# A change to a kernel

A Trainium2 kernel in Tile. Each change is traced through the code before it is run; then its result is given, and at the end why.

## The inputs

From the reference program:

~~~python
D_MODEL = 2048
BATCH = 1
SEQ = 512
DEPTH = 1
CHUNK = 64
HEAD_DIM = 128
N_HEADS_SB = 8
N_HEADS_FOX = 8
W_SB = N_HEADS_SB * HEAD_DIM
W_FOX = N_HEADS_FOX * HEAD_DIM
MIX_WIDTH = W_SB + W_FOX
IN_COLS = 3 * W_SB + 3 * W_FOX + N_HEADS_FOX
D_FF = 4 * D_MODEL
Q_BLOCK = 128
EPS = 1e-6
kernel_name = "hybrid_stickbreaking_fox_block"
_drawn_inputs = setup_inputs
def setup_inputs(seed: int = 0) -> dict:
    key = jax.random.key(seed)
    ks = jax.random.split(key, 12)
    f32 = jnp.float32
    x = jax.random.normal(ks[0], (BATCH, SEQ, D_MODEL), f32)
    g_attn = 1.0 + 0.05 * jax.random.normal(ks[1], (DEPTH, D_MODEL), f32)
    w_in = jax.random.normal(ks[2], (DEPTH, D_MODEL, IN_COLS), f32) * D_MODEL ** -0.5
    b_f = jax.random.uniform(ks[3], (DEPTH, N_HEADS_FOX), f32, 1.0, 4.0)
    g_out_sb = 1.0 + 0.05 * jax.random.normal(ks[4], (DEPTH, W_SB), f32)
    g_out_fox = 1.0 + 0.05 * jax.random.normal(ks[5], (DEPTH, W_FOX), f32)
    w_out = jax.random.normal(ks[6], (DEPTH, MIX_WIDTH, D_MODEL), f32) * MIX_WIDTH ** -0.5
    g_mlp = 1.0 + 0.05 * jax.random.normal(ks[7], (DEPTH, D_MODEL), f32)
    w_up = jax.random.normal(ks[8], (DEPTH, D_MODEL, D_FF), f32) * D_MODEL ** -0.5
    w_down = jax.random.normal(ks[9], (DEPTH, D_FF, D_MODEL), f32) * D_FF ** -0.5
    g_final = 1.0 + 0.05 * jax.random.normal(ks[10], (D_MODEL,), f32)
    return {"x": x, "g_attn": g_attn, "w_in": w_in, "b_f": b_f,
            "g_out_sb": g_out_sb, "g_out_fox": g_out_fox, "w_out": w_out,
            "g_mlp": g_mlp, "w_up": w_up, "w_down": w_down, "g_final": g_final}
def setup_inputs(seed=0):
    import zlib
    import numpy as np
    out = dict(_drawn_inputs(seed))
    spreads = {}
    factors = {}
    for name, (base, spread) in spreads.items():
        noise = np.random.default_rng([zlib.crc32(name.encode()), seed]).standard_normal(out[name].shape)
        drawn = base * np.exp(spread * noise) if base else spread * noise
        out[name] = __import__('jax').numpy.asarray(drawn.astype(out[name].dtype))
    for name, factor in factors.items():
        out[name] = (out[name] * factor).astype(out[name].dtype)
    return out
~~~

## The kernel

This version passes the check below. Parts that the changes do not touch are left out, as marked.

~~~python
from contextlib import ExitStack
import concourse.bass as bass
import concourse.tile as tile
from concourse import mybir
from concourse._compat import with_exitstack
from concourse.masks import make_identity
F32 = mybir.dt.float32
F32R = mybir.dt.float32r
AF = mybir.ActivationFunctionType
ALU = mybir.AluOpType
PSUM = bass.MemoryType.PSUM
P = 128
NT = 512
TB = NT // P
D = 2048
KC = D // P
NH = 8
DFF = 4 * D
EPS = 1e-6
SCALE = P ** -0.5
NEG = -1.0e30
WSB = NH * P
O1 = 6 * WSB
NU = DFF // P // 2
HEAD_AT = [33, 62, 96, 134, 163, 195, 230, 265, 294, 327, 362, 395.5, 419, 444, 468, 495]
TURN, WEIGH, SUM, VALUES_END = 22, 6, 7, 503
LEFT_AT = {1: 5, 6: 6, 2: 4, 5: 7, 3: 3, 7: 5, 4: 3}
OFF_Q = [896, 1024, 512, 0]
OFF_T = [0, 512, 1024, 896]
@with_exitstack
def block_kernel(ctx, tc, x, g_attn, w_in, b_f, g_out_sb, g_out_fox, w_out, g_mlp, w_up, w_down, g_final, y):
# ... lines 32 to 36 left out
    cp = ctx.enter_context(tc.tile_pool(name="const", bufs=1))
    wp = ctx.enter_context(tc.tile_pool(name="w", bufs=3))
    cp.tile([P, 96], F32, name="pad0")
    pad = ctx.enter_context(tc.tile_pool(name="pad", bufs=1, side="right"))
    pad.tile([P, 120], F32, name="pad2")
    up_cm = tc.tile_pool(name="u", bufs=1, side="right")
    up = up_cm.__enter__()
    dp = ctx.enter_context(tc.tile_pool(name="dp", bufs=1, space=bass.MemoryType.DRAM))
    acc_cm = tc.tile_pool(name="acc", bufs=4, space=PSUM)
    acc = acc_cm.__enter__()
    lows, casts, loads, scaled = [None], [None], [None], []
    def split(hi, lo, src, scale=None):
        if scale is None:
            ins = casts[0] = act.copy(hi, src)
            lows[0] = dve.tensor_tensor(lo, src, hi.bitcast(F32), op=ALU.subtract)
        else:
            ins = act.mul(hi, src, scale)
            scaled[:] = ins, dve.scalar_tensor_tensor(lo, src, scale, hi.bitcast(F32), op0=ALU.mult, op1=ALU.subtract)
        return ins
    more_parts, turn = [], [0]
    def hi_lo(n):
        turn[0] += 1
        i = turn[0] % (3 + len(more_parts))
        if i >= 3:
            return [w[:, :n] for w in more_parts[i - 3]()]
        return [wp.tile([P, 2 * NT], F32R, tag=f"w{c}", name=f"w{c}")[:, :n] for c in "hl"]
    def load_w(src, a, b):
        raw = wp.tile([P, a, b], F32, tag="wraw", name="wraw")
        src = src if isinstance(src, list) else [src]
        for i, r in enumerate(src):
            n = b // len(src)
            loads[0] = sp.dma_start(raw[:, :, i * n:(i + 1) * n], r)
# ... lines 69 to 75 left out
    def mm3(out, sh, sl, mh, ml, first, last):
        pe.matmul(out, sh, mh, start=first, stop=False, skip_group_check=True)
        pe.matmul(out, sh, ml, start=False, stop=False, skip_group_check=True)
        pe.matmul(out, sl, mh, start=False, stop=last, skip_group_check=True)
    def rsqrt(out, v, a, b):
        act.activation(a, v, AF.Ln)
        act.activation(a, a, AF.Exp, scale=-0.5)
        dve.scalar_tensor_tensor(b, a, -0.5, v, op0=ALU.mult, op1=ALU.mult)
        dve.tensor_tensor(b, b, a, op=ALU.mult)
        dve.scalar_tensor_tensor(out, b, 1.5, a, op0=ALU.add, op1=ALU.mult)
    def row_rstd(ss, name):
        v = cp.tile([P, TB], F32, name=name + "v")
        dve.tensor_reduce(v, ss, axis=mybir.AxisListType.X, op=ALU.add)
        dve.tensor_scalar(v, v, 1.0 / D, EPS, op0=ALU.mult, op1=ALU.add)
        a = cp.tile([P, TB], F32, name=name + "a")
        b = cp.tile([P, TB], F32, name=name + "b")
        rsqrt(v, v, a, b)
        return v
    def along_free(trp, r, wide):
        for t in range(TB):
            dve.tensor_copy(wide[:, t * P:(t + 1) * P], r[:, t:t + 1].to_broadcast([P, P]))
        ps = trp.tile([P, NT], F32, tag="tr", name="trb")
        for t in range(TB):
            pe.transpose(ps[:, t * P:(t + 1) * P], wide[:, t * P:(t + 1) * P], ident)
        return ps
    def u_tile(c):
        return tuple(up.tile([P, NT], F32R, tag=f"u{p}{c}", name=f"u{p}") for p in "hl")
    ident = cp.tile([P, P], F32, name="ident")
    make_identity(nc, ident)
    g_rows = cp.tile([KC, P], F32, name="g_rows")
    act.dma_start(g_rows, g_attn[0].rearrange("(h p) -> h p", p=P))
    act.preload_act_table_set("natural_log_exp_and_others")
    g_in = cp.tile([P, KC], F32, name="g_in")
    g_rest = cp.tile([P, KC + 2 * NH], F32, name="g_rest")
    g_up, g_sb, g_fx = g_rest[:, :KC], g_rest[:, KC:KC + NH], g_rest[:, KC + NH:]
    bf = cp.tile([P, NH], F32, name="bf")
    cp.tile([P, 16], F32, name="pad1")
    ss1 = cp.tile([P, TB, 4], F32, name="ss1")[:, :, :2]
    ss2 = cp.tile([P, TB, 4], F32, name="ss2")
    ss3 = cp.tile([P, TB, 4], F32, name="ss3")
    mixp_cm = tc.tile_pool(name="mix", bufs=1, side="right")
    mixp = mixp_cm.__enter__()
    X = [mixp.tile([P, 2 * TB, NT], F32, tag=f"x{i}", name="x") for i in range(2)]
    md = [dp.tile([P, NT], F32, name=f"md{h}") for h in range(2 * NH)]
    cd = dp.tile([NH, NT], F32, name="cd")
    td = [dp.tile([P, 3, KC // 2, P], F32, name=f"td{u}") for u in range(NU)]
    up_rows = w_up.rearrange("(a i p) f -> i p a f", i=2, p=P)
    early = [u for u in range(NU) if u % 8 not in (2, 5, 7)]
    tw = [[dp.tile([P, 4, 2, NT], F32, name=f"tw{c}{j}") for j in range(4)] for c in range(2)]
    order = [NH + h for h in (6, 7, 0, 1, 2, 3, 4, 5)] + list(range(NH))
    def out_rows(half, j, n):
        e = order[NH * half + 2 * j]
        return w_out[e * P:(e + 2) * P, n * NT:(n + 1) * NT].rearrange("(a p) c -> p a c", p=P)
# ... lines 129 to 131 left out
    def load_unit(k):
        kind, at_ = units[k]
        if kind == "up":
            r = mixp.tile([P, 3, KC // 2, P], F32, tag=f"x{k % 2}", name="sums")
            for j, (i, c) in enumerate(((0, 2 * at_), (0, 2 * at_ + 1), (1, 2 * at_ + 1))):
                sp.dma_start(r[:, j], up_rows[i][:, :, c * P:(c + 1) * P])
        else:
            c, j = at_
            r = mixp.tile([P, 4, 2, NT], F32, tag=f"x{k % 2}", name="wsums")
            for b, (half, n) in enumerate(((0, 2 * c), (0, 2 * c + 1), (1, 2 * c + 1), (1, 2 * c))):
                sp.dma_start(r[:, b], out_rows(half, j, n))
        raws[k] = r
    drops, raws, waiting = [0], {}, []
    def drip(low, load):
        drops[0] += 1
        with tc.issue_after(load.ins):
            if drops[0] == 2:
                load_unit(0)
                load_unit(1)
            if waiting and waiting[0][0] <= drops[0]:
                load_unit(waiting.pop(0)[1])
        i, j = divmod(drops[0] - 6, 3)
# ... lines 154 to 157 left out
        b11, b12, b22 = (r[:, b] for b in range(3))
        with tc.issue_after(low.ins):
            dve.tensor_tensor(b11, b12, b11, op=ALU.subtract)
            dve.tensor_tensor(b12, b22, b12, op=ALU.subtract)
# ... lines 162 to 167 left out
    hp_cm = tc.tile_pool(name="hp", bufs=1)
    hp = hp_cm.__enter__()
    FP, LT = {}, {}
    with tc.tile_pool(name="att", bufs=1, side="right") as at:
        utri = at.tile([P, P], F32R, name="utri")
        onesr = at.tile([P, P], F32R, name="onesr")
        hH = hp.tile([P, KC, NT], F32R, name="hH")
        hL = hp.tile([P, KC, NT], F32R, name="hL")
        xq = x.rearrange("(t p) c -> p t c", p=P)
        def transpose_x(k, trp):
            c, i = divmod(k, 4)
            ps = trp.tile([P, NT], F32, tag="tr", name="tr")
            for t in range(TB):
                pe.transpose(ps[:, t * P:(t + 1) * P], X[c // 2][:, c % 2 * TB + t, i * P:(i + 1) * P], ident)
            return split(hH[:, k, :], hL[:, k, :], ps, g_in[:, k:k + 1])
        def accumulate_v(c0, m, steps, prepare=None, more=None):
            per = NT // m
            banks = [acc.tile([P, NT], F32, tag="acc", name="accv") for _ in range(2 if more is not None else TB // per)]
            if more is not None:
                banks += [more.tile([P, NT], F32, tag="more", name="accm") for _ in range(2)]
            ps = [banks[t // per][:, t % per * m:(t % per + 1) * m] for t in range(TB)]
            k1, held = 0, []
            for j, step in enumerate(steps):
                k0, k1 = k1, k1 + step
                if prepare is not None:
# ... lines 193 to 195 left out
                if prepare is None:
                    drip(lows[0], loads[0])
                held += [(k0 + i, w[i]) for i in range(step)]
                if prepare is None and j == len(steps) - 2:
                    continue
                for t in range(TB):
                    ts = slice(t * P, (t + 1) * P)
                    for k, wk in held:
                        mm3(ps[t], hH[:, k, ts], hL[:, k, ts], *wk, k == 0 and t % per == 0, k == KC - 1)
                    yield len(held) * 3 * (m / 2400 + 0.0133)
                held = []
            return ps
        def all_of(steps):
            while True:
                try:
                    next(steps)
                except StopIteration as e:
                    return e.value
        spares, raw_turn = [], [0]
        def out_piece(p, c, j):
            src = out_rows(p > 1, j, 2 * c + (p == 3)) if p < 4 else tw[c][j][:, {5: 0, 7: 1, 6: 2, 4: 3}[p]]
            raw_turn[0] += 1
            i = raw_turn[0] % (3 + len(spares))
            raw = wp.tile([P, 2, NT], F32, tag="wraw", name="wraw") if i < 3 else spares[i - 3]()
            loads[0] = sp.dma_start(raw, src)
            hi, lo = (wp.tile([P, 2, NT], F32R, tag=f"w{q}", name=f"w{q}") for q in "hl")
            split(hi, lo, raw)
            return hi, lo
        def left_tile(p, pool_):
            LT[p] = tuple(pool_.tile([P, NH, 2 * P], F32R, tag=f"f{q}{LEFT_AT[p]}", name=f"a{q}{p}") for q in "hl")
        def left(p, j, k=1):
            m0, m1 = late["mixed"]
            ks = slice(2 * j, 2 * (j + k))
            a11, a21, a12, a22 = (m[:, ks, i:i + 2 * P] for m in (m0, m1) for i in (0, 2 * P))
            s = late["s"][j] if p in (5, 6, 3) else None
            if p == 5:
                dve.tensor_tensor(s, a21, a22, op=ALU.add)
            if p == 6:
                dve.tensor_tensor(s, s, a11, op=ALU.subtract)
            if p == 7:
                dve.tensor_tensor(a21, a11, a21, op=ALU.subtract)
            if p == 3:
                dve.tensor_tensor(a12, a12, s, op=ALU.subtract)
            if p == 1 and j < 2:
                out = [at.tile([P, 2, 2 * P], F32R, tag=f"a{q}{j}", name=f"a{q}1") for q in "hl"]
                late[1, j] = out
            else:
                out = [LT[p][q][:, ks] for q in range(2)]
            split(*out, {1: a11, 2: a12, 5: s, 6: s, 3: a12, 7: a21, 4: a22}[p])
        def out_product(ps, p, c, js, start, stop, pieces={}):
            for j in js:
                hi, lo = pieces[j] if j in pieces else out_piece(p, c, j)
                for t in range(2):
                    ts = slice(t * P, (t + 1) * P)
                    for i in range(2):
                        k = 2 * j + i
                        ah, al = (w[:, i, ts] for w in late[1, j]) if (1, j) in late and p == 1 else (w[:, k, ts] for w in LT[p])
                        mm3(ps[t], ah, al, hi[:, i], lo[:, i], start and k == 0, stop and k == NH - 1)
                yield 12 * 0.2267
        def take_v(ps, pairs=1):
            vs = [tuple(at.tile([P, TB, 2 * P], F32R, tag=f"v{c}", name=f"v{c}", bufs=3) for c in "hl") for _ in range(pairs)]
            for t in range(TB):
                for i, (vh, vl) in enumerate(vs):
                    split(vh[:, t, :], vl[:, t, :], ps[t][:, i * 2 * P:(i + 1) * 2 * P], r1[:, t:t + 1])
            return vs
        def project_q(c0, c, rb, at_):
            ps = acc.tile([P, NT], F32, tag="acc", name="accq")
            step = 8
            for k0 in range(0, KC, step):
                w = load_w(w_in[k0 * P:(k0 + step) * P, c0:c0 + P].rearrange("(a p) c -> p a c", p=P), step, P)
                drip(lows[0], loads[0])
                for i in range(step):
                    k = k0 + i
# ... lines 269 to 271 left out
            f = at.tile([P, NT], F32, tag="uh4", name="qf")
# ... lines 273 to 276 left out
        def wide(name, dt=F32):
            return at.tile([P, 1280], dt, tag=name, name=name)
        def scores(q, k):
            s = atp.tile([P, 1536], F32, tag="s", name="s")
            for i in (3, 2, 0, 1):
                n = (i + 1) * P
                qs = slice(i * P, (i + 1) * P)
                mm3(s[:, OFF_Q[i]:OFF_Q[i] + n], q[0][:, qs], q[1][:, qs], k[0][:, :n], k[1][:, :n], i != 0, True)
            return s[:, :1280]
        def rows(w):
            return [w[:, OFF_Q[i]:OFF_Q[i] + (i + 1) * P] for i in range(TB)]
        def causal(w, op, fill):
            for d, n in ((w[:, P:1280].rearrange("p (a b) -> p a b", b=384)[:, :, 256:], 3), (w[:, 896:1024], 1)):
                pool.affine_select(out=d, in_=d, compare_op=op, fill=fill, base=0,
                                   pattern=[[0, n], [-1, P]] if n > 1 else [[-1, P]], channel_multiplier=1)
        def weigh(h, hc, w, gv, here):
            pt = atp.tile([P, 1536], F32, tag="s", name="pt")
# ... lines 294 to 302 left out
            o = atp.tile([P, NT], F32, tag="o", name="o")
# ... lines 304 to 307 left out
            os_ = at.tile([P, NT], F32, tag="ul4", name="os")
            ra = at.tile([P, NT], F32, tag="uh5", name="ra")
# ... lines 310 to 316 left out
            q = atp.tile([P, NT], F32, tag="o", name="ssq")
# ... lines 318 to 343 left out
        def bias_of(h):
            cb = at.tile([P, NT], F32, tag="cb", name="cb", bufs=2)
            sp.dma_start(cb, cd[h:h + 1, :].to_broadcast([P, NT]))
            return cb
        def attend_fox(h, hc, here):
            cb = CB[hc]
            s = scores(U[hc, 0], U[hc, 1])
            w = wide("w")
            for i, r in enumerate(rows(s)):
                dve.scalar_tensor_tensor(rows(w)[i], r, cq[:, i, h:h + 1], cb[:, :(i + 1) * P], op0=ALU.add, op1=ALU.subtract)
            causal(w, ALU.is_ge, NEG)
            ml = at.tile([P, P], F32, tag="ml", name="ml")
            mx, l = ml[:, :TB], ml[:, 16:16 + TB]
            for i, r in enumerate(rows(w)):
                dve.tensor_reduce(mx[:, i:i + 1], r, axis=mybir.AxisListType.X, op=ALU.max)
            dve.tensor_scalar(mx, mx, -1.0, None, op0=ALU.mult)
            for i, r in enumerate(rows(w)):
                act.activation(r, r, AF.Exp, bias=mx[:, i:i + 1], accum_out=l[:, i:i + 1])
            dve.reciprocal(l, l)
            for i, r in enumerate(rows(w)):
                dve.tensor_scalar(r, r, l[:, i:i + 1], None, op0=ALU.mult)
            yield
            yield from weigh(NH + h, hc, w, g_fx[:, h:h + 1], here)
        o0 = 3 * WSB
        late = {}
        def v_columns(h):
            return 2 * WSB + h * P if h < NH else o0 + 2 * WSB + (h - NH) * P
        with tc.tile_pool(name="tr0", bufs=2, space=PSUM) as trp:
            def columns(out, v, n):
                ps = trp.tile([P, NT], F32, tag="tr", name="trg")
                pe.transpose(ps[:, :n], v, ident[:n, :n])
                dve.tensor_copy(out, ps[:, :n])
            def column_vectors(out, *rows):
                n = sum(r.shape[0] for r in rows)
                v = at.tile([n, P], F32, tag="rows", name="rows")
                i = 0
                for r in rows:
                    act.dma_start(v[i:i + r.shape[0], :], r)
                    i += r.shape[0]
                columns(out, v, n)
            X_AT = {0: 1, 1: 1, 2: 2, 4: 2, 6: 2, 8: 4, 12: 4}
            def prepare(k, step):
# ... lines 386 to 390 left out
                for j in range(k, k + step):
                    last = transpose_x(j, trp)
                    if j >= KC // 2:
                        for t in range(TB):
                            for c in (0, 2):
                                if j == (KC // 2 + t if c == 0 else KC - 1):
                                    with tc.issue_after(last.ins):
                                        junk = wide("ph")[:, :2 * NT].rearrange("p (a b) -> p a b", a=2)
                                        act.activation(junk, X[c // 2].rearrange("p (c t) n -> p c t n", t=TB)[:, :, t, :], AF.Square,
# ... lines 400 to 404 left out
            eps = at.tile([P, 1], F32, name="eps")
            pool.memset(eps, EPS)
            r1 = row_rstd(ss1, "r1")
            psr = along_free(trp, r1, at.tile([P, NT], F32, tag="uh4", name="rw"))
            rb = at.tile([P, NT], F32, name="rb")
            rbq = at.tile([P, NT], F32, name="rbq")
            act.copy(rb, psr)
            act.mul(rbq, psr, SCALE)
            s = at.tile([P, P], F32, tag="uh5", name="tri")
# ... lines 414 to 416 left out
            one = at.tile([P, P], F32, tag="ul5", name="one")
            pool.memset(one, 1.0)
            dve.tensor_copy(onesr, one)
        with tc.tile_pool(name="attp", bufs=1, space=PSUM) as atp:
            fl = at.tile([P, TB, NH], F32, name="fl")
            cq = at.tile([P, TB, NH], F32, name="cq")
            lf = at.tile([P, TB, 2 * NH], F32R, name="lf")
            fe = at.tile([P, TB, NH], F32, name="fe")
            for t in range(TB):
                dve.scalar_tensor_tensor(fl[:, t, :], ps[t][:, 2 * P:], r1[:, t:t + 1], bf, op0=ALU.mult, op1=ALU.add)
            V = dict(enumerate(take_v(ps)))
# ... lines 428 to 432 left out
            cps = atp.tile([P, TB, 2 * NH], F32, tag="o", name="cps")
            for t in range(TB):
                for i in range(t + 1):
                    pe.matmul(cps[:, t, :], utri if i == t else onesr, lf[:, i, :], start=(t == 0 and i == 0),
                              stop=(i == t), skip_group_check=True)
            act.copy(cq, cps[:, :, :NH])
            dve.tensor_tensor(cq, cq, cps[:, :, NH:], op=ALU.add)
            def turn_bias():
                cT = atp.tile([P, NT], F32, tag="o", name="cT")
                for t in range(TB):
                    pe.transpose(cT[:NH, t * P:(t + 1) * P], cq[:, t, :], ident)
                ckT = at.tile([NH, NT], F32, tag="ckT", name="ckT")
                act.copy(ckT, cT[:NH])
                sp.dma_start(cd, ckT)
            U, CB = {}, {}
            def project(i):
                h = order[i]
                e = (o0 if h >= NH else 0) + h % NH * P
                yield from project_q(e, 2 * (i % 2), rbq, (i, 0))
                yield from project_q(e + WSB, 2 * (i % 2) + 1, rb, (i, 1))
            def values(*pairs):
                c = [v_columns(order[2 * i]) for i in pairs]
                c = c[:1] if c[-1] == c[0] + 2 * (len(c) - 1) * P else c
                n = len(pairs) * 2 * P
                ps = yield from accumulate_v(c, n, [2 * NT // n] * (KC * n // (2 * NT)))
                with tc.high_priority():
                    V.update(zip(pairs, take_v(ps, len(pairs))))
            def residual(h, n, tiles):
                for t in range(2):
                    sp.dma_start(tiles[t], xq[:, 2 * h + t, n * NT:(n + 1) * NT])
                return tiles
            def two(c, dt=F32):
                return [up.tile([P, NT], dt, tag=f"u{p}{c}", name="r") for p in "hl"]
            def load_mixed(k):
                sp.dma_start(late["mixed"][k // NH][:, k % NH, :], md[order[k]])
            def before_outputs():
                late["mixed"] = [mixp.tile([P, NH, NT], F32, tag=f"x{i}", name="mixed") for i in range(2)]
                for k in range(2 * NH - 4):
                    load_mixed(k)
                left(1, 0)
                left(1, 1)
            def after_values(*what):
                with tc.issue_after(scaled[0].ins), tc.issue_after(scaled[1].ins):
                    left(*what)
            def first_outputs():
                for k in (2 * NH - 4, 2 * NH - 3):
                    load_mixed(k)
                hp_cm.__exit__(None, None, None)
                pool_ = ctx.enter_context(tc.tile_pool(name="form", bufs=1, reuse_waits="tile"))
                FP.update((p, pool_) for p in (5, 6, 7, 4))
                spares.append(lambda: at.tile([P, 2, NT], F32, tag="raw4", name="wraw"))
                left_tile(1, pool_)
                after_values(1, 2, 2)
                late["A"] = [[acc.tile([P, NT], F32, tag="acc", name="acca") for _ in range(2)] for c in range(2)]
                late[1, 1, 0], late[1, 1, 1] = (residual(0, 2 * c, two(2 + c)) for c in range(2))
                late["s"] = [w.rearrange("p (a b) -> p a b", a=2) for c in range(2) for w in two(c)]
                for p in (6, 2, 5):
                    left_tile(p, pool_)
                for c in range(2):
                    for j in range(4):
                        yield from out_product(late["A"][c], 1, c, [j], True, True)
                        if c == 0 and j < 3:
                            after_values(5, j)
                            after_values(6, j)
                    add(late[1, 1, c], late["A"][c])
                for c in range(2):
                    for j in range(3):
                        yield from out_product(late["A"][c], 6, c, [j], False, False)
                        if c == 0 and j == 0:
                            after_values(2, 0, 2)
                        if c == 0 and j == 1:
                            after_values(2, 2)
            def add(r, ps):
                for t in range(2):
                    dve.tensor_tensor(r[t], r[t], ps[t], op=ALU.add)
            def in_turn():
                for i in range(2 * NH):
                    yield from project(i)
                    if i in (2, 6, 10):
                        yield from values(i // 2, i // 2 + 1)
                before_outputs()
                yield from values(NH - 1)
                yield from first_outputs()
            def head(i):
                h = order[i]
                here = (lambda: late["mixed"][1][:, i - NH, :]) if i >= 2 * NH - 2 else None
                return (attend_fox if h >= NH else attend_sb)(h % NH, i, here)
            steps = [(HEAD_AT[0] - 9, 0, -2)]
            for i in range(2 * NH):
                a = HEAD_AT[i]
                c = a + TURN + WEIGH if i != 2 * NH - 2 else VALUES_END + 3
                steps += [(a, i, 0), (a + TURN, i, 1), (c, i, 2), (c + SUM, i, 3)]
                if order[i] >= NH:
# ... lines 526 to 528 left out
            def run(i, part):
                with tc.high_priority():
                    if part < -1:
                        turn_bias()
                    elif part < 0:
                        CB[i] = bias_of(order[i] - NH)
                    else:
                        next(heads[i], None)
            with tc.manual_schedule(engines={pe.engine}):
                now = 0.0
                for dt in in_turn():
                    now += dt
                    while steps and steps[0][0] <= now:
                        run(*steps.pop(0)[1:])
                for step in steps:
                    run(*step[1:])
    form_b = ctx.enter_context(tc.tile_pool(name="formb", bufs=1, reuse_waits="tile"))
    FP.update((p, form_b) for p in (1, 2, 3))
    sm = ctx.enter_context(tc.tile_pool(name="sm", bufs=2, reuse_waits="tile"))
    hx = ctx.enter_context(tc.tile_pool(name="hx", bufs=1, reuse_waits="tile"))
    sga_cm = tc.tile_pool(name="sga", bufs=1, reuse_waits="tile")
    sgs = [sga_cm.__enter__()]
    xp_cm = tc.tile_pool(name="xp", bufs=1, reuse_waits="tile")
    xp = xp_cm.__enter__()
    xd = [dp.tile([P, TB, NT], F32, name=f"xd{n}") for n in range(4)]
    F = {p: [None, None] for p in range(1, 8)}
    def form_tile(p, c):
        F[p][c] = FP[p].tile([P, KC // 4, 2, 2 * P], F32R, tag=f"f{'hl'[c]}{p}", name=f"f{'hl'[c]}{p}")
    def form_part(p, n):
        pair = F[p][n // 2][:, 2 * (n % 2):2 * (n % 2) + 2]
        return pair[:, :, 0, :], pair[:, :, 1, :]
    def hidden_form(p, c, out, s):
        a11, a21, a12, a22 = (c[:, :, i, j:j + 2 * P] for i in range(2) for j in (0, 2 * P))
        if p == 5:
            dve.tensor_tensor(s, a21, a22, op=ALU.add)
        if p == 6:
            dve.tensor_tensor(s, s, a11, op=ALU.subtract)
        if p == 7:
            dve.tensor_tensor(a21, a11, a21, op=ALU.subtract)
        if p == 3:
            dve.tensor_tensor(a12, a12, s, op=ALU.subtract)
        split(*out, {1: a11, 2: a12, 5: s, 6: s, 4: a22, 7: a21, 3: a12}[p])
    A_ORDER = (1, 4, 5, 6, 2, 7, 3)
    H, trs = {}, {}
    def turn_block(h, n, r):
        for t in range(2):
            sp.dma_start(xd[n][:, 2 * h + t, :], r[t])
        for q in range(2):
            tr = trp.tile([P, 2, 2 * P], F32, tag="tr", name="tr1")
            for t in range(2):
                for i in range(2):
                    pe.transpose(tr[:, i, t * P:(t + 1) * P], r[t][:, (2 * q + i) * P:(2 * q + i + 1) * P], ident)
            for i in range(2):
                k = 2 * q + i
                act.mul(H[h][:, n, k, :], tr[:, i, :], g_up[:, 4 * n + k:4 * n + k + 1])
    def squares(h, n, r):
        for t in range(2):
            junk = xp.tile([P, NT], F32, tag="junk", name="junk2")
            act.activation(junk, r[t], AF.Square, accum_out=ss2[:, 2 * h + t, n:n + 1])
    def block_sides(n):
        return [H[h][:, n].rearrange("p (a i) t -> p a i t", i=2)[:, :, i] for i in range(2) for h in range(2)]
    def up_form(p, n):
        a11, a21 = (H[h][:, n].rearrange("p (a i) t -> p a i t", i=2)[:, :, 0] if h in H else None for h in range(2))
        a12, a22 = (H[h][:, n].rearrange("p (a i) t -> p a i t", i=2)[:, :, 1] if h in H else None for h in range(2))
        if p == 5:
            late["t", n] = xp.tile([P, 2, 2 * P], F32, tag="s12", name="s12")
            dve.tensor_tensor(late["t", n], a21, a22, op=ALU.add)
        s = late.get(("t", n))
        if p == 6:
            dve.tensor_tensor(s, s, a11, op=ALU.subtract)
# ... lines 599 to 602 left out
    def sides(n):
        return [H[h][:, n].rearrange("p (a i) t -> p a i t", i=2)[:, :, i] for i in range(2) for h in range(2)]
    def side(p, n):
        a11, a21, a12, a22 = sides(n)
        return {5: late["t", n] if p in (5, 6) else None, 6: late["t", n] if p in (5, 6) else None, 7: a21, 3: a12, 4: a22}[p]
    def to_sum(p, n):
        a11, a21, a12, a22 = sides(n)
        if p == 5:
            late["t", n] = xp.tile([P, 2, 2 * P], F32, tag="s12", name="s12")
            dve.tensor_tensor(late["t", n], a21, a22, op=ALU.add)
        if p == 6:
            dve.tensor_tensor(late["t", n], late["t", n], a11, op=ALU.subtract)
        if p == 3:
            dve.tensor_tensor(a12, a12, late["t", n], op=ALU.subtract)
        if p == 7:
            dve.tensor_tensor(a21, a11, a21, op=ALU.subtract)
    def to_high(p, n):
        act.copy(form_part(p, n)[0], side(p, n))
    def to_low(p, n):
        hi, lo = form_part(p, n)
        dve.tensor_tensor(lo, side(p, n), hi.bitcast(F32), op=ALU.subtract)
    pc_cm = tc.tile_pool(name="pc", bufs=4, space=PSUM, reuse_waits="tile")
    pc = pc_cm.__enter__()
    A = late["A"]
    spares[:] = [lambda q=q: hx.tile([P, 2, NT], F32, tag=f"hx{q}", name="wraw") for q in range(2)]
    def run_all(steps):
        for _ in steps:
            pass
    out_cm = tc.manual_schedule(engines={pe.engine})
    out_cm.__enter__()
    left(2, 3)
    left(5, 3)
    left(6, 3)
    C = [[pc.tile([P, NT], F32, tag="pc", name="accc") for _ in range(2)] for c in range(2)]
    left_tile(3, form_b)
    r11 = [late[1, 1, c] for c in range(2)]
    for c in range(2):
        for j in range(4):
            run_all(out_product(C[c], 2, c, [j], True, True))
            left(3, 2 * c + j // 2) if j % 2 else None
        add(r11[c], C[c])
    r22p = [sgs[0].tile([P, 2, 2, NT], F32, tag="c", name="r22")][0]
    r22 = [residual(1, 2 * c + 1, [r22p[:, c, t] for t in range(2)]) for c in range(2)]
    left_tile(7, FP[5])
    C = [[pc.tile([P, NT], F32, tag="pc", name="accc") for _ in range(2)] for c in range(2)]
    for c in range(2):
        for j in range(4):
            run_all(out_product(C[c], 5, c, [j], True, False))
            if j % 2:
                left(7, 2 * c + j // 2)
        add(r22[c], C[c])
    r12 = [residual(0, 2 * c + 1, two(c)) for c in range(2)]
    H[0] = mixp.tile([P, 4, 4, 2 * P], F32, tag="x0", name="h0")
    for c in range(2):
        run_all(out_product(C[c], 3, c, range(4), False, True))
        add(r12[c], C[c])
    left_tile(4, form_b)
    for c in range(2):
        run_all(out_product(A[c], 6, c, [3], False, False))
        left(4, 2 * c, 2)
        add(r12[c], A[c])
    H[1] = mixp.tile([P, 4, 4, 2 * P], F32, tag="x1", name="h1")
    pc_cm.__exit__(None, None, None)
    trp_cm = tc.tile_pool(name="tr1", bufs=2, space=PSUM, side="right", reuse_waits="tile")
    trp = trp_cm.__enter__()
    for p in (1, 2, 4, 6, 7):
        for c in range(2):
            form_tile(p, c)
    for c in range(2):
        for j in range(4):
            run_all(out_product(A[c], 7, c, [j], False, False))
# ... lines 674 to 692 left out
        add(r22[c], A[c])
    r21 = [residual(1, 2 * c, two(2 + c)) for c in range(2)]
    for c in range(2):
        form_tile(5, c)
# ... lines 697 to 710 left out
    GROUPS = [(0, 3), (3, 3)] + [(u, 4) for u in range(6, NU - 2, 4)]
    ufd, at_unit = {}, {}
    for u0, n in GROUPS:
        ufd[u0, n] = {p: dp.tile([P, 2, n, 2 * P], F32, name=f"ufd{p}_{u0}") for p in range(1, 8)}
        for j in range(n):
            at_unit[u0 + j] = (u0, n), j
    usd = [dp.tile([P, 2, 2, NT], F32, name=f"usd{u}") for u in range(2)]
    def first_raw(src):
        raw_turn[0] += 1
        i = raw_turn[0] % 5
        r = wp.tile([P, KC // 2, P], F32, tag="wraw", name="wq") if i < 3 else hx.tile([P, KC // 2, P], F32, tag=f"hx{i - 3}", name="wq")
        sp.dma_start(r, src)
        return r
    class Unit:
        def __init__(self, u):
# ... lines 726 to 732 left out
            def blocks():
                return rw.tile([P, 2, KC // 2, P], F32, tag="rw", name="wu")
            def wide(src):
                raw = rw.tile([P, KC // 2, 2 * P], F32, tag="rw", name="wu")
                sp.dma_start(raw, src)
                return [raw[:, :, j * P:(j + 1) * P] for j in range(2)]
# ... lines 739 to 752 left out
        def open_banks(self):
            self.B, self.C, self.A = (ups.tile([P, NT], F32, tag=c, name=f"ps{c}") for c in "bca")
        def more(self, p):
            self.b[p] = first_raw(td[self.u][:, {5: 0, 7: 1, 6: 2}[p]])
        def others(self):
            u = self.u
            last = up_rows[1][:, :, 2 * u * P:2 * (u + 1) * P]
            raw = rw.tile([P, KC // 2, 2 * P], F32, tag="rw", name="wu")
            sp.dma_start(raw, last)
            b21, b22 = (raw[:, :, j * P:(j + 1) * P] for j in range(2))
            self.b.update({3: b22, 4: b21})
        def split_part(self, p):
            hi, lo = (w.rearrange("p (a b) -> p a b", b=P) for w in hi_lo(2 * NT))
            if p == 5 and self.raw:
                dve.tensor_tensor(self.b[7], self.b[7], self.b[5], op=ALU.subtract)
                dve.tensor_tensor(self.b[5], self.b[5], self.b[1], op=ALU.subtract)
            if p == 6 and self.raw:
                dve.tensor_tensor(self.b[6], self.b[6], self.b[5], op=ALU.subtract)
            if p == 4 and self.u < 2:
                dve.tensor_tensor(self.b[4], self.b[4], self.b[6], op=ALU.subtract)
            split(hi, lo, self.b[p])
            if p == 2 and self.u > 1:
                dve.tensor_tensor(self.b[4], self.b[4], self.b[6], op=ALU.subtract)
            self.parts[p] = hi, lo
        def product(self, p):
            if p not in self.parts:
                self.split_part(p)
            self.multiply(p)
            self.close(p)
        def multiply(self, p):
            hi, lo = self.parts.pop(p)
            ps = {1: self.A, 6: self.A, 7: self.A, 4: self.A, 2: self.B, 5: self.C, 3: self.C}[p]
            for a in range(KC // 2):
                both = F[p][a // 4][:, a % 4].rearrange("p s c -> p (s c)")
                pe.matmul(ps, hi[:, a, :], both, start=a == 0 and p in (1, 2, 5), stop=False, skip_group_check=True)
            for a in range(KC // 2):
                pe.matmul(ps[:, :2 * P], lo[:, a, :], F[p][a // 4][:, a % 4, 0, :], start=False, stop=a == KC // 2 - 1, skip_group_check=True)
        def close(self, p):
            if p == 2:
                if self.u % 2 == 0:
                    hidden[0] = sgs[self.u // 2 % 2].tile([P, 2, 2, NT], F32, tag="c", name="c")
# ... lines 794 to 796 left out
            if p in (1, 6, 7):
                self.m = (sr if p == 6 else sm).tile([P, NT], F32, tag="m", name=f"s{p}", bufs=2 if p == 6 else 1)
# ... lines 799 to 801 left out
                if p == 1:
                    self.m1 = self.m
            def sums(out, m):
                dve.tensor_tensor(out, m[:, t1], m[:, t2], op=ALU.add)
# ... lines 806 to 808 left out
            if p == 2:
                dve.tensor_tensor(self.m1, self.m1, self.B, op=ALU.add)
                sums(self.c[:, 0, t1], self.m1)
            if p == 4:
                act.copy(self.c[:, 0, t2], self.A[:, t1])
# ... lines 814 to 819 left out
    def store_form(p, c, u):
        st = wp.tile([P, 2, 2, 2 * P], F32R, tag="wraw", name="st")
        hidden_form(p, c, (st[:, 0], st[:, 1]), c[:, :, 1, 2 * P:])
        (g0, j0), (g1, j1) = (at_unit[u + i] for i in range(2))
        if g0 == g1:
            sp.dma_start(ufd[g0][p][:, :, j0:j0 + 2, :], st.bitcast(F32))
        else:
            for i, (g, j) in enumerate(((g0, j0), (g1, j1))):
                sp.dma_start(ufd[g][p][:, :, j, :], st[:, :, i, :].bitcast(F32))
    def store_last(u, h):
        st = wp.tile([P, 2, NT], F32R, tag="wraw", name="su")
        split(st[:, 0], st[:, 1], hidden[0][:, u, h])
        sp.dma_start(usd[u][:, :, h, :], st.bitcast(F32))
    ORDER = (1, 5, 2, 6, 3, 7, 4)
    UF_AT = dict(zip(ORDER, (1, 5, 6, 2, 7, 4, 3)))
    SUM_AT = dict(zip(ORDER[1:], (1, 5, 6, 2, 7, 4)))
    QUADS = [[2, 3], [4, 7]]
    M, uf = {}, {}
    def x2(t, n):
        return M[QUADS[t // 2][n // 2]][:, t % 2, n % 2, :]
    def load_uf(p, group):
        uf[p] = FP[UF_AT[p]].tile([P, 2, group[1], 2 * P], F32R, tag=f"fh{UF_AT[p]}", name=f"uf{p}")
        sp.dma_start(uf[p].bitcast(F32), ufd[group][p])
    def load_b(group, db):
        u0, n = group
        rows_ = w_down[2 * u0 * P:2 * (u0 + n) * P].rearrange("(u s p) c -> s p u c", s=2, p=P)
        b = []
        for s in range(2):
            for j in range(2):
                t_ = rw.tile([P, n, NT], F32, tag="rw", name="wd")
                c0 = j * 2 * NT + db * NT
                sp.dma_start(t_, rows_[s][:, :, c0:c0 + NT])
                b.append(t_)
        return b
    def second(p, b, db, n, first):
        b11, b12, b21, b22 = b
        if p == 5:
            dve.tensor_tensor(b11, b12, b11, op=ALU.subtract)
        if p == 6:
            dve.tensor_tensor(b11, b22, b11, op=ALU.subtract)
        if p == 4:
            dve.tensor_tensor(b21, b21, b11, op=ALU.subtract)
        if p == 7:
            dve.tensor_tensor(b12, b22, b12, op=ALU.subtract)
        src = {1: b11, 2: b21, 5: b11, 6: b11, 4: b21, 7: b12, 3: b22}[p]
        ps = M1[db] if p == 1 else dps.tile([P, 2, NT], F32, tag="dps", name="accd")
        for u0 in range(0, n, 2):
            m = min(2, n - u0)
            hi, lo = (w.rearrange("p (a b) -> p a b", a=m) for w in hi_lo(m * NT))
            split(hi, lo, src[:, u0:u0 + m, :])
            for t in range(2):
                ts = slice(t * P, (t + 1) * P)
                for u in range(m):
                    mm3(ps[:, t, :], uf[p][:, 0, u0 + u, ts], uf[p][:, 1, u0 + u, ts], hi[:, u, :], lo[:, u, :],
                        u0 + u == 0 and (first or p != 1), u0 + u == n - 1)
        if p == 1:
            return
        if first:
            if p not in M:
                M[p] = FP[SUM_AT[p]].tile([P, 2, 2, NT], F32, tag=f"fl{SUM_AT[p]}", name=f"m{p}")
            act.copy(M[p][:, :, db, :], ps)
        else:
            dve.tensor_tensor(M[p][:, :, db, :], M[p][:, :, db, :], ps, op=ALU.add)
    def add_residual(p, db):
        t0, j = {2: (0, 0), 3: (0, 1), 4: (1, 0), 7: (1, 1)}[p]
        r = wp.tile([P, 2, NT], F32, tag="wraw", name="xr")
        sp.dma_start(r, xd[2 * j + db][:, 2 * t0:2 * t0 + 2, :])
        with tc.issue_after(casts[0].ins):
            for t in range(2):
                act.mul(r[:, t], r[:, t], v2[:, 2 * t0 + t:2 * t0 + t + 1])
        dve.tensor_tensor(M[p][:, :, db, :], M[p][:, :, db, :], r, op=ALU.add)
        if p == 7:
            dve.tensor_tensor(M[4][:, :, db, :], M[4][:, :, db, :], r, op=ALU.subtract)
    def parts_at(pool_, tag):
        t_ = pool_.tile([P, 2, 2 * NT], F32R, tag=tag, name="wx")
        return [t_[:, 0], t_[:, 1]]
    def parts_hx():
        return [hx.tile([P, 2 * NT], F32R, tag=f"hx{q}", name="wx") for q in range(2)]
# ... lines 898 to 901 left out
    def out_step(j):
        run_all(out_product(A[1], 4, 1, [j], False, True, ahead))
# ... lines 904 to 933 left out
    ups_cm = tc.tile_pool(name="ups", bufs=2, space=PSUM, reuse_waits="tile")
# ... lines 935 to 980 left out
    sgb_cm = tc.tile_pool(name="sgb", bufs=1, reuse_waits="tile")
    sgs.append(sgb_cm.__enter__())
    rw = ctx.enter_context(tc.tile_pool(name="rw", bufs=5, side="right", reuse_waits="tile"))
    sr_cm = tc.tile_pool(name="sr", bufs=2, side="right", reuse_waits="tile")
    sr = sr_cm.__enter__()
    mps_cm = tc.tile_pool(name="mps", bufs=1, space=PSUM, side="right", reuse_waits="tile")
    mps = mps_cm.__enter__()
    M1.append(mps.tile([P, 2, NT], F32, name="m1_0"))
    u0.others()
    u1.others()
    for who, p in ((u0, 6), (u1, 5), (u0, 7), (u1, 6), (u0, 4), (u1, 7), (u0, 3)):
        who.product(p)
    more_parts.append(parts_hx)
    out_cm.__exit__(None, None, None)
    old = u1
    for u in range(2, NU + 1):
        new = Unit(u) if u < NU else None
        if u == NU - 1:
            for p in ORDER:
                load_uf(p, GROUPS[0])
            b_first = load_b(GROUPS[0], 0)
        if new is None:
            second(1, b_first, 0, GROUPS[0][1], True)
        for i, (who, p) in enumerate(((new, 1), (new, 5), (old, 4), (new, 6), (old, 3), (new, 2), (new, 7))):
            if who is None:
                continue
            who.product(p)
            if u == 3 and p == 6:
                v2 = cp.tile([P, TB], F32, name="v2")
                dve.tensor_reduce(v2, ss2, axis=mybir.AxisListType.X, op=ALU.add)
                dve.tensor_scalar(v2, v2, 1.0 / D, EPS, op0=ALU.mult, op1=ALU.add)
                ev = cp.tile([P, TB], F32, name="ev")
                dve.scalar_tensor_tensor(ev, v2, EPS, v2, op0=ALU.mult, op1=ALU.mult)
            if todo and u < NU - 1 and i in (0, 2, 4, 5):
                store_form(*todo.pop(0))
            if p == 3 and who.u % 2 == 1 and who.u < NU - 2:
                todo += [(q, who.pair, who.u - 1) for q in A_ORDER]
        old = new
    ups_cm.__exit__(None, None, None)
    sr_cm.__exit__(None, None, None)
    mps2_cm = tc.tile_pool(name="mps2", bufs=1, space=PSUM, side="right", reuse_waits="tile")
    M1.append(mps2_cm.__enter__().tile([P, 2, NT], F32, name="m1_1"))
    dps_cm = tc.tile_pool(name="dps", bufs=2, space=PSUM, reuse_waits="tile")
    dps = dps_cm.__enter__()
    more_parts.append(lambda: parts_at(FP[3], "fl3"))
    ws, us = {}, [None, None]
    def last_weights(n, at_):
        raw = rw.tile([P, 4, NT], F32, tag="rw", name="wl")
        f = 2 * (NU - 2)
        sp.dma_start(raw, w_down[f * P:(f + 4) * P, n * NT:(n + 1) * NT].rearrange("(a p) c -> p a c", p=P))
        for u in range(2):
            t_ = at_[u]([P, 2, 2, NT], f"ws{n}_{u}")
            ws[n, u] = (t_[:, 0], t_[:, 1])
            split(t_[:, 0], t_[:, 1], raw[:, 2 * u:2 * u + 2, :])
    def in_form(p):
        return lambda shape, name: FP[UF_AT[p]].tile(shape, F32R, tag=f"fh{UF_AT[p]}", name=name)
    def last_hidden(u, *tiles):
        us[u] = []
        for i in range(2):
            t_ = tiles[i]([P, 2, NT], f"us{u}_{i}")
            sp.dma_start(t_.bitcast(F32), usd[u][:, :, i, :])
            us[u].append((t_[:, 0], t_[:, 1]))
# ... lines 1043 to 1045 left out
    for g, group in enumerate(GROUPS):
        last = g == len(GROUPS) - 1
        for db in range(2):
            if last and db == 1:
                in_w = lambda shape, name: wp.tile(shape, F32R, tag="wraw", name=name)
                last_hidden(0, in_w, in_w)
                last_weights(0, [lambda shape, name, i=i: spare.tile(shape, F32R, name=name) for i in range(2)])
            b = b_first if g + db == 0 else load_b(group, db)
            for i, p in enumerate(ORDER):
                if g + db + i:
                    second(p, b, db, group[1], g == 0)
                if db == 1 and not last:
                    load_uf(p, GROUPS[g + 1])
                if g == 0 and jobs and db + i:
                    with tc.issue_after(casts[0].ins), tc.issue_after(lows[0].ins):
                        jobs.pop(0)()
                if g > 1 and pieces and i == 2:
                    add_residual(*pieces.pop(0))
        if g == 1:
            sgb_cm.__exit__(None, None, None)
            sga_cm.__exit__(None, None, None)
            spare = ctx.enter_context(tc.tile_pool(name="spare", bufs=1, reuse_waits="tile"))
    last_low = lows[0]
    both = FP[UF_AT[1]].tile([P, 2, 2, NT], F32R, tag=f"fh{UF_AT[1]}", name="us1")
    last_hidden(1, *(lambda shape, name, i=i: both[:, i] for i in range(2)))
    def closing(db, *sums):
        for o, a, b_ in sums:
            dve.tensor_tensor(*(M1[db] if i == 1 else M[i][:, :, db, :] for i in (o, a, b_)), op=ALU.add)
    def last_product(t, n, pool_, tag):
        ts = slice(t * P, (t + 1) * P)
        ps = pool_.tile([P, NT], F32, tag=tag, name="acce")
        for i in range(4):
            wh, wl = ws[n, i // 2]
            mm3(ps, *(h[:, ts] for h in us[i // 2][i % 2]), wh[:, i % 2, :], wl[:, i % 2, :], i == 0, i == 3)
        ins = dve.tensor_tensor(x2(t, n), x2(t, n), ps, op=ALU.add)
        junk = spare.tile([P, NT], F32, tag="junk", name="junk3")
        act.activation(junk, x2(t, n), AF.Square, accum_out=ss3[:, t, n:n + 1])
        if (t, n) != (TB - 1, 3):
            pool.tensor_tensor(x2(t, n), x2(t, n), gf[:, n * NT:(n + 1) * NT], op=ALU.mult)
        return ins
    def last_row(t):
        v, a, b_ = (cp.tile([P, 1], F32, name=f"{c}3{t}") for c in "vab")
# ... lines 1088 to 1095 left out
        if t < TB - 1:
            for i, q in enumerate((sp, act)):
                m = M[QUADS[t // 2][i]][:, t % 2]
                if t < 2:
# ... lines 1100 to 1103 left out
        else:
# ... lines 1105 to 1108 left out
            for n, q in ((0, sp), (3, act), (2, sp), (1, act)):
                q.dma_start(rows_[:, n * NT:(n + 1) * NT], x2(t, n))
    with tc.issue_after(last_low.ins):
        last_weights(1, [in_form(5), in_form(2)])
        for db in range(2):
# ... lines 1114 to 1120 left out
    tps = ctx.enter_context(tc.tile_pool(name="tps", bufs=4, space=PSUM, reuse_waits="tile"))
    acc = ctx.enter_context(tc.tile_pool(name="acc2", bufs=4, space=PSUM, reuse_waits="tile"))
    gf = FP[3].tile([P, D], F32, tag="fl3", name="gf")
# ... lines 1124 to 1132 left out
    for t in range(2, TB):
        for n in range(4):
            ins = last_product(t, n, *banks[n % 2])
        with tc.issue_after(ins.ins):
            last_row(t)
_INS = ["x", "g_attn", "w_in", "b_f", "g_out_sb", "g_out_fox", "w_out", "g_mlp", "w_up", "w_down", "g_final"]
_OUTS = [((1, 512, 2048), "float32")]
def kernel(**inputs):
# ... lines 1141 to 1147 left out
    for name in _INS:
        a = _np.ascontiguousarray(inputs[name])
        arrays[f"in_{name}_dram"] = a
        args.append(nc.dram_tensor(f"in_{name}_dram", a.shape, _mybir.dt.from_np(a.dtype), kind="ExternalInput").ap())
    for i, (shape, dtype) in enumerate(_OUTS):
        dt = _mybir.dt.from_np(_np.dtype(dtype))
        args.append(nc.dram_tensor(f"out_{i}_dram", shape, dt, kind="ExternalOutput").ap())
    with _tile.TileContext(nc, schedule_with_timeline_sim=True) as tc:
        block_kernel(tc, *args)
    r = _run(nc, [arrays], core_ids=[0])
# ... lines 1158 to 1160 left out
~~~

## The check

Each version is built for the chip and then run in the instruction-level simulator with its race detector on. The run must end, and the outputs must be finite and agree with the reference within bounds. A version can fail by a data race, a semaphore race, a deadlock, NaN or inf, wrong values, a read of memory that it has not written, or a refusal by the build. The simulator fills memory that was never written with NaN and refuses most reads of bytes that still belong to an earlier tile. Tile gives a tile its slot at its first write; tiles of one tag take their slots in the order in which the code first writes them, while other ready work may be reordered; a deadlock over slots is found when the kernel is built.

## Change 1, to the kernel above

~~~diff
--- before.py
+++ after.py
@@ -223,12 +223,15 @@
             return hi, lo
         def left_tile(p, pool_):
             LT[p] = tuple(pool_.tile([P, NH, 2 * P], F32R, tag=f"f{q}{LEFT_AT[p]}", name=f"a{q}{p}") for q in "hl")
+        def left_after(*what):
+            with tc.issue_after(casts[0].ins), tc.issue_after(lows[0].ins):
+                left(*what)
         def left(p, j, k=1):
             m0, m1 = late["mixed"]
             ks = slice(2 * j, 2 * (j + k))
             a11, a21, a12, a22 = (m[:, ks, i:i + 2 * P] for m in (m0, m1) for i in (0, 2 * P))
             s = late["s"][j] if p in (5, 6, 3) else None
-            if p == 5:
+            if p == 5 and j == 3:
                 dve.tensor_tensor(s, a21, a22, op=ALU.add)
             if p == 6:
                 dve.tensor_tensor(s, s, a11, op=ALU.subtract)
@@ -471,9 +474,10 @@
                     load_mixed(k)
                 left(1, 0)
                 left(1, 1)
-            def after_values(*what):
-                with tc.issue_after(scaled[0].ins), tc.issue_after(scaled[1].ins):
-                    left(*what)
+                late["s"] = [w.rearrange("p (a b) -> p a b", a=2) for c in range(2) for w in two(c)]
+                for j in range(3):
+                    m0, m1 = late["mixed"]
+                    dve.tensor_tensor(late["s"][j], m0[:, 2 * j:2 * j + 2, 2 * P:], m1[:, 2 * j:2 * j + 2, 2 * P:], op=ALU.add)
             def first_outputs():
                 for k in (2 * NH - 4, 2 * NH - 3):
                     load_mixed(k)
@@ -482,26 +486,25 @@
                 FP.update((p, pool_) for p in (5, 6, 7, 4))
                 spares.append(lambda: at.tile([P, 2, NT], F32, tag="raw4", name="wraw"))
                 left_tile(1, pool_)
-                after_values(1, 2, 2)
+                with tc.issue_after(scaled[0].ins), tc.issue_after(scaled[1].ins):
+                    left(1, 2, 2)
                 late["A"] = [[acc.tile([P, NT], F32, tag="acc", name="acca") for _ in range(2)] for c in range(2)]
                 late[1, 1, 0], late[1, 1, 1] = (residual(0, 2 * c, two(2 + c)) for c in range(2))
-                late["s"] = [w.rearrange("p (a b) -> p a b", a=2) for c in range(2) for w in two(c)]
                 for p in (6, 2, 5):
                     left_tile(p, pool_)
                 for c in range(2):
                     for j in range(4):
                         yield from out_product(late["A"][c], 1, c, [j], True, True)
-                        if c == 0 and j < 3:
-                            after_values(5, j)
-                            after_values(6, j)
+                        if j < 3:
+                            left_after(6 if c else 5, j)
                     add(late[1, 1, c], late["A"][c])
                 for c in range(2):
                     for j in range(3):
                         yield from out_product(late["A"][c], 6, c, [j], False, False)
-                        if c == 0 and j == 0:
-                            after_values(2, 0, 2)
-                        if c == 0 and j == 1:
-                            after_values(2, 2)
+                        if c == 1 and j == 0:
+                            left_after(2, 0, 2)
+                        if c == 1 and j == 1:
+                            left_after(2, 2)
             def add(r, ps):
                 for t in range(2):
                     dve.tensor_tensor(r[t], r[t], ps[t], op=ALU.add)
@@ -631,15 +634,17 @@
     out_cm = tc.manual_schedule(engines={pe.engine})
     out_cm.__enter__()
     left(2, 3)
-    left(5, 3)
-    left(6, 3)
     C = [[pc.tile([P, NT], F32, tag="pc", name="accc") for _ in range(2)] for c in range(2)]
     left_tile(3, form_b)
     r11 = [late[1, 1, c] for c in range(2)]
     for c in range(2):
         for j in range(4):
             run_all(out_product(C[c], 2, c, [j], True, True))
-            left(3, 2 * c + j // 2) if j % 2 else None
+            if c == 1 and j == 0:
+                left_after(5, 3)
+                left_after(6, 3)
+            if j % 2:
+                left_after(3, 2 * c + j // 2)
         add(r11[c], C[c])
     r22p = [sgs[0].tile([P, 2, 2, NT], F32, tag="c", name="r22")][0]
     r22 = [residual(1, 2 * c + 1, [r22p[:, c, t] for t in range(2)]) for c in range(2)]
@@ -649,7 +654,7 @@
         for j in range(4):
             run_all(out_product(C[c], 5, c, [j], True, False))
             if j % 2:
-                left(7, 2 * c + j // 2)
+                left_after(7, 2 * c + j // 2)
         add(r22[c], C[c])
     r12 = [residual(0, 2 * c + 1, two(c)) for c in range(2)]
     H[0] = mixp.tile([P, 4, 4, 2 * P], F32, tag="x0", name="h0")
@@ -1001,7 +1006,7 @@
             b_first = load_b(GROUPS[0], 0)
         if new is None:
             second(1, b_first, 0, GROUPS[0][1], True)
-        for i, (who, p) in enumerate(((new, 1), (new, 5), (old, 4), (new, 6), (old, 3), (new, 2), (new, 7))):
+        for i, (who, p) in enumerate(((new, 1), (old, 4), (new, 5), (new, 6), (old, 3), (new, 2), (new, 7))):
             if who is None:
                 continue
             who.product(p)
~~~

### Trace

1. The diff, in order.
- `left_after` is new: it runs `left` behind `casts[0]` and `lows[0]`.
- In `left`, the sum `a21 + a22` is kept only for `p == 5 and j == 3`.
- `before_outputs` now takes `late["s"]` from `two(c)` (tags `uh0`, `ul0`, `uh1`, `ul1`) and adds slices of the two mixed tiles for j = 0, 1, 2.
- In `first_outputs`, the `late["s"]` line goes, part 5 is made in the c = 0 pass and part 6 in the c = 1 pass, and part 2 moves to c = 1 of product 6.
- After attention, `left(5, 3)` and `left(6, 3)` move into product 2, and parts 3 and 7 go through `left_after`.
- In the unit loop, `(old, 4)` precedes `(new, 5)`.

2. `left_after`: do its edges close a loop? They point to the last `act.copy` and the last subtract of `split` with `scale is None`, both traced earlier, each on its own engine. `out_product` runs such a split through `out_piece` before each call. Edges to earlier instructions on the same engine form no loop by themselves.

3. Are the moved sum's operands the same ones? In `left`, the generator over `(m0, m1)` and `(0, 2 * P)` gives a11 = m0[0:256], a21 = m0[256:512], a12 = m1[0:256], a22 = m1[256:512]. The new line adds `m0[:, 2j:2j+2, 2 * P:]` and `m1[:, 2j:2j+2, 2 * P:]`, which are a21 and a22. Both are [128, 2, 256] fp32, and `late["s"][j]` is a [128, 512] tile seen as [128, 2, 256]. Both inputs are in SBUF and start at partition 0, so VectorE may take them. The arithmetic is right.

4. Is `late["s"]` free that early? `project(i)` uses columns 2·(i % 2) and the next one, so i = 14 holds 0 and 1, and i = 15 holds 2 and 3. `values(7)` costs 4 × 16 × 3 × (256/2400 + 0.0133), about 23 units. With `VALUES_END` = 503, `before_outputs` is near 480. Head 14 begins at 468, so its `scores` read of columns 0 and 1 is traced before the new tiles are first written. Head 15, at 495, reads columns 2 and 3 only. By these constants the slot has its last reader already in the trace; part of `project_q` is left out, so the exact time rests on `VALUES_END`.

5. Who writes the rows that the moved sum reads? `load_mixed(k)` fills `late["mixed"][k // NH][:, k % NH, :]`. In `before_outputs` the loop is `for k in range(2 * NH - 4)`, that is k = 0 to 11:
- k = 0 to 7 fill m0 rows 0 to 7;
- k = 8 to 11 fill m1 rows 0 to 3.

The new loop, by trip:
- j = 0 reads rows 0 and 1 of both tiles: written.
- j = 1 reads rows 2 and 3 of both: written.
- j = 2 reads rows 4 and 5 of both. m0 rows 4 and 5 are written by k = 4 and 5. m1 rows 4 and 5 belong to k = 12 and 13.

6. Does another line fill m1 rows 4 and 5 first? The loads of k = 12 and 13 are `for k in (2 * NH - 4, 2 * NH - 3): load_mixed(k)` at the start of `first_outputs`. `in_turn` calls `before_outputs()`, then all of `values(NH - 1)`, then `first_outputs()`. Within attention the only other writer is `here`, which is set for `i >= 2 * NH - 2` and gives `late["mixed"][1][:, i - NH, :]`: i = 14 and 15, rows 6 and 7. Heads 12 and 13 get `here` = None, and their results come back through `md[order[k]]`. Parts of `weigh` are left out, but it receives no view of m1 for those two heads. So rows 4 and 5 have no writer ahead of the j = 2 sum.

7. Can the scheduler still put the loads first? The dependence is derived from the order in which the code traces the accesses. A read traced before a write makes the later DMA wait for the read, so the j = 2 sum comes ahead of loads 12 and 13 on every schedule. It is thus no race either: the two accesses are ordered, in the wrong direction. Before the change the sum was made in `after_values(5, j)`, after those loads.

8. What lies in those bytes? m1 is `mixp` tag `x1`, bufs = 1, which earlier held X[1] and then the `raws` tiles of odd k from `load_unit`. The m1 tile takes that slot at its first write, the DMA of k = 8. Bytes of rows 4 and 5 then still belong to the earlier tile: row 4 begins at 4 × 2048 = 8192 bytes of a 16384-byte partition row, and a `sums` tile of 3 × 8 × 128 × 4 = 12288 bytes or a `wsums` tile of 16384 bytes reaches at least all of rows 4 and 5 (8192 to 12287). The simulator refuses such a read, so it stops before wrong sums could reach an output.

9. Order of the other left parts. Product 6 needs LT[6] for j = 0 to 2: made at c = 1 of the first loop, ahead of the second loop. `left(6, j)` alters s in place after `left(5, j)` has split it. Part 2 for j = 0 to 2 is made before `left(3, ...)` rewrites a12; `left(2, 3)` is first after attention. `left(5, 3)` and `left(6, 3)` fall at c = 1, j = 0, before `left(3, 3)` at c = 1, j = 3, before product 5, and before `left(7, 3)` changes a21. These agree.

10. Unit loop: `(old, 4)` still follows the old unit's 2 and 7 and precedes its 3. Product 4 accumulates into the old A bank, while `(new, 5)` opens the new unit's C bank. With `bufs=2` for tags a, b and c the two units have separate banks, and part 5 allocates no `m` tile. Parts of `close` are left out, but nothing printed conflicts.

11. Weighing: the one fault found is the j = 2 sum, which reads m1 rows 4 and 5, columns 256 to 511, before the loads of k = 12 and 13. It is met on every schedule, before the output products. Leftover bytes of an earlier tile make a refused read likelier than NaN or finite wrong values. The forecast is a failure by reading memory this tile has not written.

Verdict before the run: it reads memory that it has not written, or goes out of bounds (chance of passing: 3 in 100).

### Result

The version read memory that it had not written, or went out of bounds.

~~~text
RuntimeError: Attempt to read data for sbuf tensor mixed_4990 (id: 588) accessed memory that's potentially conflicting with
  - sums_4688 (line 135, id: 551)
~~~

## Trying a fix

Steps 5 to 8 found this fault. `mixed_4990` (id 588) is the `x1` tile read by the j = 2 sum; `sums_4688` (id 551, line 135) is the `load_unit` tile still owning those bytes. That sum must follow loads 12 and 13, so `left(5, 2)` should make it.

~~~diff
--- before.py
+++ after.py
@@ -232,5 +232,5 @@
             a11, a21, a12, a22 = (m[:, ks, i:i + 2 * P] for m in (m0, m1) for i in (0, 2 * P))
             s = late["s"][j] if p in (5, 6, 3) else None
-            if p == 5 and j == 3:
+            if p == 5 and j > 1:
                 dve.tensor_tensor(s, a21, a22, op=ALU.add)
             if p == 6:
@@ -476,5 +476,5 @@
                 left(1, 1)
                 late["s"] = [w.rearrange("p (a b) -> p a b", a=2) for c in range(2) for w in two(c)]
-                for j in range(3):
+                for j in range(2):
                     m0, m1 = late["mixed"]
                     dve.tensor_tensor(late["s"][j], m0[:, 2 * j:2 * j + 2, 2 * P:], m1[:, 2 * j:2 * j + 2, 2 * P:], op=ALU.add)
~~~

The early sums read only rows 0 to 3 of both mixed tiles, filled by loads 0 to 3 and 8 to 11. Sum 2 is made once, in `left(5, 2)`, after loads 12 and 13; sum 3 stays there. No tile is added. The risk left is a fault hidden until now: the earlier reuse of `uh0` and `ul0`, or the reordered unit products, whose helpers are partly left out. Passing is likely. Chance of passing: 86 in 100.

The patched version passed the check.

The pass confirms that the j = 2 sum was the only fault the check met. The patch cures it: `left(5, 2)` now reads those rows after their loads; the version was not run on a chip. It gives up the early sum for j = 2 and keeps those for j = 0 and 1. Another place for that sum is just after the load loop in `first_outputs`. No run tested the two hunks apart.

## Why change 1 failed

The rule that decides the case is that a tile's bytes must be written before they are read, and that most reads of stale bytes of an earlier tile are refused. It comes from the check's description. Before the change `after_values(5, j)` made the sums after all the loads they needed. By the code a chip would be harmed too: the sum would take leftover data, and part 5, and parts 6 and 3 built on it, would be wrong for j = 2 (not run).

The trace in hindsight. Steps 5 to 8 decided it, and they hold. The message settles what step 8 left open, whether the leftovers are a `sums` or a `wsums` tile: it is `sums`. Step 4 rested on `VALUES_END` as a guide to the time, with `project_q` partly left out, and step 6 on the partly hidden `weigh`. The pass of the patched version, which keeps the early sums in `uh0` and `ul0`, shows that their reuse met no deadlock over slots when the kernel was built.

To carry over. When a computation is moved ahead of part of a tile's loads, list the rows loaded by that point and compare them with the rows read by every trip of the moved loop.
